# A change to a kernel

A Trainium2 kernel in raw Bass. Each change is traced through the code before it is run; then its result is given, and at the end why.

## The inputs

From the reference program:

~~~python
D_MODEL = 1024
BATCH = 1
SEQ = 512
DEPTH = 1
N_BRANCH = 4
MIX = D_MODEL // 4
ML_HEADS = 4
ML_DH = MIX // ML_HEADS
ML_CHUNK = 64
GLA_HEADS = 4
GLA_DH = MIX // GLA_HEADS
GLA_RANK = 16
GLA_TAU = 16.0
GLA_CHUNK = 16
CONF_WIDTH = 31
SC_WIDTH = 3
FFN_WIDTH = 3
FFN_HIDDEN = ((8 * D_MODEL // 3 + 255) // 256) * 256
EPS = 1e-6
IN_SPLITS = (
    ("ml_q", MIX), ("ml_k", MIX), ("ml_v", MIX), ("ml_o", MIX),
    ("ml_i", ML_HEADS), ("ml_f", ML_HEADS),
    ("gla_q", MIX), ("gla_k", MIX), ("gla_v", MIX), ("gla_r", MIX), ("gla_a", GLA_RANK),
    ("conf", 2 * MIX),
    ("sc", 3 * MIX),
    ("gate", N_BRANCH * D_MODEL),
)
IN_WIDTH = sum(w for _, w in IN_SPLITS)
POOL_WIDTH = D_MODEL // 2
POOL_GROUPS = 4
POOL_GROUP_DIM = POOL_WIDTH // POOL_GROUPS
POOL_WINDOWS = (2, 4, 8, 16)
N_HEADS = 8
HEAD_DIM = 64
ATTN_WIDTH = N_HEADS * HEAD_DIM
ROT_DIM = HEAD_DIM // 4
ROPE_THETA = 500000.0
IDX_HEADS = 8
IDX_DIM = 64
TOPK_MAX = 256
Q_BLOCK = 128
def setup_inputs(seed=0):
    out = dict(first_inputs(seed))
    for name, value in second_inputs(seed + 1).items():
        if name != "x":
            out[name + "_2"] = value
    return out
def setup_inputs(seed=0):
    import zlib
    import numpy as np
    out = dict(_drawn_inputs(seed))
    spreads = {}
    factors = {'tm_post_g': 3.066,
     'cm_post_g': 3.112,
     'ml_i_bias': 64.0,
     'ml_norm_g': 7.443,
     'gla_a_bias': 6.866,
     'gla_norm_g': 6.089,
     'conf_dw_b': 8.0,
     'conf_ln_g': 6.412,
     'conf_ln_b': 34.152,
     'conf_out_b': 25.09,
     'merge_gate_b': 8.0,
     'conv_b_2': 4.422,
     'norm_mix_g_2': 2.955,
     'norm_ffn_g_2': 3.384}
    for name, (base, spread) in spreads.items():
        noise = np.random.default_rng([zlib.crc32(name.encode()), seed]).standard_normal(out[name].shape)
        drawn = base * np.exp(spread * noise) if base else spread * noise
        out[name] = __import__('jax').numpy.asarray(drawn.astype(out[name].dtype))
    for name, factor in factors.items():
        out[name] = (out[name] * factor).astype(out[name].dtype)
    return out
~~~

## The kernel

This version passes the check below. Parts that the changes do not touch are left out, as marked.

~~~python
import numpy as np
import concourse.bass as bass
from concourse import mybir
from contextlib import ExitStack
FP32 = mybir.dt.float32
F32R = mybir.dt.float32r
U32 = mybir.dt.uint32
ALU = mybir.AluOpType
ACT = mybir.ActivationFunctionType
AX = mybir.AxisListType
P = 128
D = 1024
S = 512
KT = D // P
TT = S // P
MIX = D // 4
MT = MIX // P
HD = 64
MH = MIX // HD
GC = 16
NC = S // GC
CPT = P // GC
CONF_W = 31
FF = 2816
FT = FF // P
EPS = 1e-6
NEG = -1.0e30
TAKEN = -3.0e38
TOPK = S // 4
NH2 = 8
POOL_G = 4
# ... lines 32 to 47 left out
COLUMN = {}
# ... lines 49 to 56 left out
CONST_AT = {}
# ... lines 58 to 66 left out
        at, n = CONST_AT[name]
# ... lines 68 to 99 left out
        self.bank, self.n, self.full = bank, n, None
# ... lines 101 to 103 left out
        self.turn = {}
        self.order = []
    def take(self, banks, times=1):
        k = self.turn.get(banks, 0)
        self.turn[banks] = k + 1
        b = banks[k % len(banks)]
        self.used[b] += 1
        t = Tile(b, self.used[b])
        self.used[b] += times - 1
        self.order.append((t, times))
        return t
# ... lines 115 to 120 left out
GEMM, AUX, HOLD = (0, 1, 2, 3), (4, 5, 6), (7,)
GATE_OF = {"y3": "gate3", "y2": "gate2", "y0": "gate0", "y1": "gate1", "yp": "gp", "ya": "ga"}
ORDER = {0: tuple(range(8)), 1: tuple(range(8)), 2: (7, 0, 1, 2, 3, 4, 5, 6), 3: tuple(range(8))}
def program(nc, A, out):
    ctx = ExitStack()
    with ctx:
# ... lines 127 to 129 left out
        def sem(name):
            if name not in sems:
                sems[name] = ctx.enter_context(nc.semaphore(name))
            return sems[name]
# ... lines 134 to 137 left out
        h_hi = sb("h_hi", [P, KT, S], F32R)
        h_lo = sb("h_lo", [P, KT, S], F32R)
        y_hi = sb("y_hi", [P, 4, S], F32R)
# ... lines 141 to 147 left out
        tbuf = sb("tbuf", [P, 2, S])
# ... lines 149 to 153 left out
        bank = [ctx.enter_context(nc.psum_tensor(f"bank{b}", [P, 512], FP32)) for b in range(8)]
# ... lines 155 to 163 left out
        def const(name):
            at, n = CONST_AT[name]
            return cst[:, at:at + n]
        def col(name, i=0, n=1):
            at = COLUMN[name]
            return par[:, at + i:at + i + n]
# ... lines 170 to 172 left out
        gates, merged = area(0, KT, S), area(KT * S, KT, S)
        sc_z, sc_c, sc_acc = area(0, MT, 2 + S), area(1040, MT, S), area(2080, MT, S)
        cf_u, cf_s, cf_acc = area(4096, MT, 30 + S), area(5184, MT, S), area(6208, MT, S)
        R = 2 * KT * S
# ... lines 177 to 187 left out
        ml_v = area(R + 3072, TT, MH * (HD + 1))
# ... lines 189 to 200 left out
        masks = [area(R + 6144 + P * (qt * (qt + 1) // 2), (qt + 1) * P) for qt in range(TT)]
        at_s, at_pt, pool_w = area(R + 7424, 2, S), area(R + 8448, 2, S), area(R + 7424, POOL_G, P)
        o_tok, gain_final = area(0, TT, D), area(FT * S + 4 * S, D)
        c_act, ml_gt, ml_mt, ml_d, ml_ms = small[:, 0:8], small[:, 48:64], small[:, 64:80], small[:, 96:100], small[:, 100:116]
        one = small[:, 249:250]
        iw_t, at_m, at_sum = small[:, 16:48], small[:, 192:208], small[:, 208:224]
# ... lines 207 to 211 left out
        full = [sem(f"bank_full{b}") for b in range(8)]
        read = [sem(f"bank_read{b}") for b in range(8)]
        def wait_full(eng, t, i=0):
            s, n, step = t.full
            eng.wait_ge(s, n + i * step)
        def wait_read(eng, t, i=0):
            eng.wait_ge(read[t.bank], t.n + i)
# ... lines 219 to 221 left out
        def done(ins, t):
            ins.then_inc(t.full[0], 1)
        def release(ins, t):
            ins.then_inc(read[t.bank], 1)
        class Chain:
            def __init__(self, eng, name):
                self.eng, self.sem, self.n = eng, sem(name), 0
            def tick(self, ins):
                ins.then_inc(self.sem, 1)
                self.n += 1
                return self.n
            def link(self, ins):
                self.eng.wait_ge(self.sem, self.tick(ins))
        U, unit = {}, 0
        for name, n in [("sc", 3), ("conf", 2), ("ifa", 1), ("ml", 4), ("gate3", 4), ("y3", 1), ("gla", 4),
# ... lines 237 to 239 left out
                        ("ga", 4), ("ya", 2), ("wo2", 4), ("up2", FT), ("down2", FT // 2)]:
            U[name] = unit
            unit += n
        N_UNITS = unit
# ... lines 244 to 249 stand in the diff
        def take_all(name):
            T[name] = [tiles.take((b,)) for b in range(8)]
        take("vec", AUX, len(VECTORS))
        take("xT", AUX, KT)
        take("ss0", HOLD)
        take("ada0", AUX)
# ... lines 256 to 268 stand in the diff
        take("gla", GEMM, 8)
        take("gl_z", AUX, MT)
        take("gl_kdT", AUX, MT)
        for t in range(MT):
# ... lines 273 to 289 left out
        take("ss4", HOLD)
        for name, n in (("pool", 4), ("q", 4), ("k", 4), ("v", 4), ("iq", 4), ("ikw", 1)):
            take(name, GEMM, n)
        take("pl", AUX, POOL_G)
# ... lines 294 to 309 stand in the diff
        take("up2", GEMM, 4, FT // 2)
        take_all("down2")
        take("fin", GEMM, 2 * TT)
        for name, per, step in [(n, 2, 1) for n in ("sc", "conf", "ml", "gla", "gate0", "gate1", "gate2", "gate3", "wo", "pool", "q", "k",
                                                    "v", "iq", "gp", "ga", "wo2")] + \
                [("up1", 2, 2), ("up2", 2, 2), ("ifa", 1, 1), ("ikw", 1, 1), ("yp", 4, 1), ("ya", 4, 1)] + \
                [(f"y{b}", 8, 1) for b in range(4)]:
            for n in range(per - 1, len(T[name]), per):
                T[name][n].full = (w_used, U[name] + (n + 1) // per, step)
        for name in ("down1", "down2"):
            T[name][7].full = (w_used, U[name] + FT // 2, 0)
        for n in range(6):
            T[f"ss{n}"][0].full = (sem("sq_used"), KT * (n + 1), 0)
        T["ada0"][0].full, T["ada1"][0].full = (sem("ada_turned"), 8, 0), (sem("ada_turned"), 24, 0)
        tiles.number(full)
        READ_FIRST = (7, 0, 1, 2, 3, 4, 5, 6)
        IN_ORDER = tuple(range(KT))
        block = ctx.enter_context(nc.Block())
        @block.sync
        def _(sp):
# ... lines 330 to 332 left out
            def put(u, dst, src):
                sp.dma_start(dst, src).then_inc(loaded[u % 2], 16)
# ... lines 335 to 464 left out
        def _(act):
            ch = Chain(act, "act_step")
            for g, group in enumerate(VECTORS):
                r = 0
                for name, n in group:
# ... lines 470 to 477 left out
                    act.dma_start(rows_in[r:r + n, g, :], src).then_inc(sem("vec_in"), 16)
# ... lines 479 to 482 left out
            def split(u, i=0, units=0):
                act.wait_ge(loaded[u % 2], loaded_at(u) + (i * 16 if units else 0))
                if u >= 2:
                    act.wait_ge(w_used, u - 1 + i)
                act.activation(w_hi[u % 2][:, :], raw[u % 2][:, :], ACT.Copy).then_inc(hi_done, 1)
# ... lines 488 to 499 left out
            def rsqrt(t, src=None):
                wait_full(act, t)
                ch.link(act.activation(rstd[:, :], bank[t.bank][:, :], ACT.Ln, bias=eps))
                act.activation(rstd[:, :], rstd[:, :], ACT.Exp, scale=-0.5).then_inc(read[t.bank], 1)
            hn = [0]
            def norm_hi(shift=None):
                for c in range(KT):
# ... lines 507 to 509 left out
                    act.activation(h_hi[:, c, :], tbuf[:, c % 2, :], ACT.Identity, bias=b).then_inc(sem("h_hi"), 1)
            def y_split(src, k, n):
                act.wait_ge(sem("y_src"), n)
                act.activation(y_hi[:, k, :], src, ACT.Copy).then_inc(sem("y_hi"), 1)
            def out_of(t, dst, func, **kw):
                wait_full(act, t)
                src = bank[t.bank][:, :]
                if len(dst.shape) == 3:
                    src = src[:, 0:dst.shape[1] * dst.shape[2]].rearrange("p (a b) -> p a b", a=dst.shape[1])
                release(act.activation(dst, src, func, **kw), t)
            def gate_step(name, c, bias, u, used):
                split(u + 1)
                for k in range(2):
                    cc = 2 * c + k
                    if used is not None:
                        wait_read(act, T[used][cc])
                    out_of(T[name][cc], gates[:, cc, :], ACT.Sigmoid, **({} if bias is None else {"bias": col("merge_gate_b", bias + cc)}))
            wait_read(act, T["vec"][0])
            act.activation(c_act, col("c", 0, KT), ACT.Silu).then_inc(sem("c_act"), 1)
# ... lines 529 to 554 left out
            u = U["ml"]
            for k, (dst, func, scale) in enumerate(((ml_q, ACT.Copy, LOWER), (ml_k, ACT.Copy, 1.0), (None, None, None),
                                                    (ml_o, ACT.Sigmoid, 1.0))):
                split(u + k + 1)
# ... lines 559 to 572 stand in the diff
                h, j = divmod(n, TT)
                N = S - j * P
                wait_full(act, T["ml_d"][n])
                if n >= 2:
# ... lines 577 to 587 stand in the diff
                y_split(ml_q[:, k, :], k, 3 + k)
            u = U["gla"]
            act.wait_ge(sem("y_lo"), 6)
            for k, (dst, func, scale) in enumerate(((gl_q, ACT.Copy, LOWER), (gl_k, ACT.Copy, 1.0), (None, None, None),
# ... lines 592 to 596 left out
            for c in range(MT):
# ... lines 598 to 601 left out
                act.activation(gl_e[:, c, :], gl_e[:, c, :], ACT.Ln, bias=1.0).then_inc(sem("gl_ln"), 1)
            TAU = 1.0 / 16.0
            for c in range(MT):
# ... lines 605 to 612 left out
                act.activation(gl_a[:, c * NC:(c + 1) * NC], gl_bs[:, c, GC - 1::GC], ACT.Exp, scale=TAU).then_inc(sem("gl_exp"), 1)
# ... lines 614 to 641 left out
            def merged_hi(n):
                for c in range(KT):
                    act.wait_ge(sem("added"), KT * n + c + 1)
                    act.activation(h_hi[:, c, :], merged[:, c, :], ACT.Copy).then_inc(sem("h_hi"), 1)
            def keep_and_square(name, order):
                for c in order:
# ... lines 648 to 652 left out
                    act.activation(sq[:, n % 2, :], bank[t.bank][:, :], ACT.Square).then_inc(read[t.bank], 1)
# ... lines 654 to 662 left out
            def ffn(n, taps, bias):
                up, down = U["up" + n], U["down" + n]
                with act.Fori(0, FT // 2) as i:
                    for k in range(2):
                        split(up + k + 1, i * 2, 2)
                        act.wait_ge(sem("hid" + n), i * 2 + 1)
                        for part in range(2):
# ... lines 670 to 675 left out
                            act.activation(cbuf[:, k, part, :], bank[t.bank][:, :], ACT.Identity,
                                           scale=par[:, bass.ds(i * 2 + at, 1)], **kw).then_inc(sem("center" + n), 1)
                        wait_read(act, T["up" + n][2 * k], i)
                        act.activation(cbuf[:, k, 0, :], cbuf[:, k, 0, :], ACT.Silu).then_inc(sem("silu" + n), 1)
                def part_hi(d, i=0, at=None):
# ... lines 681 to 684 left out
                    act.activation(y_hi[:, k:k + 2, :].rearrange("p a b -> p (a b)"), work[:, bass.ds(i * (2 * S) + d * 2 * S, 2 * S)],
                                   ACT.Copy).then_inc(sem("down_hi" + n), 1)
# ... lines 687 to 711 left out
            for g in range(POOL_G):
                t = T["pl"][g]
                wait_full(act, t)
                act.activation(y_hi[:, g, :], bank[t.bank][:, :], ACT.Identity, scale=col("pool_scale_2", g)).then_inc(sem("y_hi"), 1)
# ... lines 716 to 742 left out
            def indexer(qt):
                N = (qt + 1) * P
# ... lines 745 to 756 left out
            indexer(2)
            for c in range(2, 4):
                gate_step("gp", c, None, U["gp"] + c, None)
# ... lines 760 to 790 stand in the diff
            squares(3)
            rsqrt(T["ss5"][0])
            norm_hi()
            ffn("2", ("conv_w_2/0", "conv_w_2/1", "conv_w_2/2"), "conv_b_2")
            for tt in range(TT):
                for k in range(2):
                    t = T["fin"][2 * tt + k]
                    wait_full(act, t)
                    act.activation(tbuf[:, k, :], bank[t.bank][:, :], ACT.Square,
                                   accum_out=fin_s[:, 2 * tt + k:2 * tt + k + 1]).then_inc(sem("fin_sq"), 1)
# ... lines 801 to 803 left out
                act.activation(r, r, ACT.Exp, scale=-0.5).then_inc(sem("fin_rstd"), 1)
        @block.tensor
        def _(pe):
            def weights_ready(u, i=0):
                pe.wait_ge(parted[u % 2], u // 2 + 1 + i)
            def three(dst, u, at, n, hi, lo, first, last):
                s = u % 2
                pe.matmul(dst, w_hi[s][:, at:at + n], hi, start=first, stop=False)
                pe.matmul(dst, w_hi[s][:, at:at + n], lo, start=False, stop=False)
                return pe.matmul(dst, w_lo[s][:, at:at + n], hi, start=False, stop=last)
# ... lines 814 to 818 left out
            def ada_columns(t, n, first):
                if n == first:
                    wait_free(pe, t)
                pe.wait_ge(sem("ada_summed"), n + 1)
                for k in range(2):
                    at = 2 * (n - first) + k
# ... lines 825 to 831 stand in the diff
                    wait_free(pe, t, j)
# ... lines 833 to 842 stand in the diff
                    wait_free(pe, t)
                    for m in range(2):
                        for k in range(KT):
                            tok = slice((2 * n + m) * P, (2 * n + m + 1) * P)
                            mm = three_v(bank[t.bank][:, m * 256:(m + 1) * 256], u, k * 256, 256, h_hi[:, k, tok], h_lo[:, k, tok],
                                         k == 0, k == KT - 1)
                    done(mm, t)
            def turn(t, parts):
                wait_free(pe, t)
                for at, src in parts:
                    r, n = src.shape[0], src.shape[1]
                    mm = pe.transpose(bank[t.bank][0:n, at:at + r], src, ident[0:r, 0:r])
                done(mm, t)
            sn = [0]
            def mean_square(t, banks=None, cs=range(KT)):
                if cs[0] == 0:
                    wait_free(pe, t)
                for c in cs:
# ... lines 861 to 866 left out
                    mm = pe.matmul(bank[t.bank][:, :], const("ones_d"), sq[:, n % 2, :], start=c == 0, stop=c == KT - 1)
                    mm.then_inc(sem("sq_used"), 1)
# ... lines 869 to 881 left out
            u = U["sc"]
            for k in range(3):
                column_unit(u + k, T["sc"][2 * k:2 * k + 2], fresh=k == 0)
# ... lines 885 to 902 stand in the diff
                wait_free(pe, t)
                pe.matmul(bank[t.bank][:, 0:N], const("sel")[0:MH, h * P:(h + 1) * P], ml_nm[0:MH, j * P:S], start=True, stop=False)
                done(pe.matmul(bank[t.bank][:, 0:P], ident, const("causal_st"), start=False, stop=True), t)
                t = T["ml_qk"][n]
                wait_free(pe, t)
                done(pe.matmul(bank[t.bank][:, 0:N], ml_k[lo:lo + HD, h // 2, j * P:(j + 1) * P], ml_q[lo:lo + HD, h // 2, j * P:S],
                               start=True, stop=True), t)
            def ml_values(h):
                t = T["ml_n"][h]
                wait_free(pe, t)
                for i in range(TT):
                    wait_read(pe, T["ml_qk"][h * TT + i])
                    for j in range(i + 1):
                        mm = pe.matmul(bank[t.bank][:, i * (HD + 1):(i + 1) * (HD + 1)], ml_p[:, h % 2, j, i * P:(i + 1) * P],
                                       ml_v[:, j, h * (HD + 1):(h + 1) * (HD + 1)], start=j == 0, stop=j == i)
                done(mm, t)
            for c in range(2):
# ... lines 920 to 929 stand in the diff
            def gate_units(name):
                for c in range(4):
                    column_unit(U[name] + c, T[name][2 * c:2 * c + 2])
# ... lines 933 to 939 stand in the diff
            for c in range(MT):
                t = T["gl_z"][c]
                wait_free(pe, t)
# ... lines 943 to 946 left out
            for c in range(MT):
                wait_read(pe, T["gl_kdT"][c])
                for j in range(TT):
# ... lines 950 to 953 left out
                    for hh in range(2):
                        mm = pe.matmul(bank[t.bank][hh * HD:(hh + 1) * HD, :], gl_kdt[:, c, j * P + hh * HD:j * P + (hh + 1) * HD],
# ... lines 956 to 959 left out
                for hh in range(2):
                    n, rows = 2 * c + hh, slice(hh * HD, (hh + 1) * HD)
# ... lines 962 to 964 left out
                    for j in range(TT):
                        mm = pe.matmul(bank[t.bank][:, j * P:(j + 1) * P], gl_k[rows, c, j * P:(j + 1) * P],
# ... lines 967 to 970 left out
                    for j in range(TT):
                        mm = pe.matmul(bank[o.bank][rows, j * P:(j + 1) * P], gl_v[:, j, h * HD:(h + 1) * HD], gl_at[:, j, :],
                                       start=j == 0, stop=False, skip_group_check=True)
                    mm.then_inc(sem("gl_at_used"), 1)
                    pe.wait_ge(sem("gl_state"), c + 1)
                    for k in range(1, NC):
                        mm = pe.matmul(bank[o.bank][rows, k * GC:(k + 1) * GC], gl_u[rows, :, k - 1], gl_q[rows, c, k * GC:(k + 1) * GC],
# ... lines 978 to 1002 left out
            def ffn(n):
# ... lines 1004 to 1010 left out
                def down_unit(d, i=0, first=False, last=False):
# ... lines 1012 to 1024 left out
                    if not last:
                        mm.then_inc(w_used, 1)
# ... lines 1027 to 1067 left out
            def indexer(qt):
                pe.wait_ge(sem("roped"), 13)
                for h in range(NH2):
                    t, lo = T["idx"][(qt - 1) * NH2 + h], (h % 2) * HD
# ... lines 1072 to 1074 left out
            def gate_two(name, c0, c1):
                for c in range(c0, c1):
                    column_unit(U[name] + c, T[name][2 * c:2 * c + 2])
# ... lines 1078 to 1080 left out
            indexer(1)
            gate_two("gp", 0, 2)
            indexer(2)
            gate_two("gp", 2, 4)
# ... lines 1085 to 1103 stand in the diff
                    wait_free(pe, o)
                for kb in range(qt + 1):
# ... lines 1106 to 1120 stand in the diff
                column_unit(U["wo2"] + c, T["wo2"][2 * c:2 * c + 2], fresh=c == 0)
            mean_square(T["ss5"][0])
            ffn("2")
            for tt in range(TT):
# ... lines 1125 to 1129 left out
        def _(dve):
            ch = Chain(dve, "dve_step")
            def lo(u, i=0):
# ... lines 1133 to 1136 left out
            def norm_lo(ss, gains, shift=None):
                wait_read(dve, T[ss][0])
                for c in range(KT + 1):
# ... lines 1140 to 1144 left out
                    if c:
                        k = c - 1
                        hn[0] += 1
                        dve.wait_ge(sem("h_hi"), hn[0])
# ... lines 1149 to 1152 left out
            def y_lo_of(src, k, n):
                dve.wait_ge(sem("y_hi"), n)
                dve.tensor_tensor(y_lo[:, k, :], src, y_hi[:, k, :].bitcast(FP32), ALU.subtract).then_inc(sem("y_lo"), 1)
# ... lines 1156 to 1165 left out
            def ada_sum(n, unit):
                dve.wait_ge(sem(f"ada_in{n % 8}"), 16 * (n // 8 + 1))
                ch.link(dve.tensor_scalar(unit[:, 0, :], unit[:, 0, :], c_act[:, 0:1], None, ALU.mult))
                for k in range(1, KT):
                    ins = dve.scalar_tensor_tensor(out=unit[:, 0, :], in0=unit[:, k, :], scalar=c_act[:, k:k + 1], in1=unit[:, 0, :],
# ... lines 1171 to 1173 left out
                ins.then_inc(sem("ada_summed"), 1)
# ... lines 1175 to 1220 left out
            def conf_taps(a, b):
                for tap in range(a, b):
                    for c in range(2):
                        dve.wait_ge(ch.sem, ch.n - 1)
# ... lines 1225 to 1230 stand in the diff
            ch.tick(dve.memset(r(5), 1.0))
            ch.link(dve.tensor_scalar(r(3), r(1), 0.0, None, ALU.min))
            ch.link(dve.tensor_tensor(r(3), r(3), r(2), ALU.subtract))
            ch.link(dve.tensor_tensor_scan(r(1), r(5), r(3), 0.0, ALU.mult, ALU.add))
            ch.link(dve.tensor_tensor(r(4), r(0), r(1), ALU.subtract))
            ch.link(dve.tensor_tensor_scan(nm, r(4), r(4), 0.0, ALU.max, ALU.max))
# ... lines 1237 to 1257 stand in the diff
                ins = dve.tensor_tensor(cf_acc[:, c, :], cf_acc[:, c, :], bank[t.bank][:, :], ALU.subtract)
                ins.then_inc(sem("cf_centered"), 1)
            dve.wait_ge(sem("cf_centered"), 2)
            dve.nop().then_inc(read[t.bank], 1)
            wait_read(dve, T["cf_var"][0])
# ... lines 1263 to 1270 stand in the diff
            ins.then_inc(sem("ml_cols"), 1)
            dve.wait_ge(sem("ml_cols"), 1)
            dve.nop().then_inc(read[t.bank], 1)
            def ml_weights(h, j):
                n, N = h * TT + j, S - j * P
                wait_read(dve, T["ml_d"][n])
                wait_full(dve, T["ml_qk"][n])
                release(dve.tensor_tensor(ml_p[:, h % 2, j, j * P:S], bank[T["ml_qk"][n].bank][:, 0:N], tbuf[:, n % 2, 0:N], ALU.mult),
                        T["ml_qk"][n])
            def ml_divide(h):
                t = T["ml_n"][h]
                wait_full(dve, t)
                v = bank[t.bank][:, 0:TT * (HD + 1)].rearrange("p (i e) -> p i e", i=TT)
                ch.link(dve.tensor_scalar(ml_d, v[:, :, HD], -1.0, None, ALU.mult))
                ch.link(dve.tensor_tensor(ml_d, v[:, :, HD], ml_d, ALU.max))
                ch.link(dve.tensor_tensor(ml_d, ml_d, ml_mt[:, h:16:MH], ALU.max))
                ch.link(dve.reciprocal(ml_d, ml_d))
                release(dve.tensor_tensor(ml_h[:, :, h * HD:(h + 1) * HD], v[:, :, 0:HD], ml_d.unsqueeze(2).broadcast_to([P, TT, HD]),
                                          ALU.mult), t)
            dve.wait_ge(sem("ml_floor"), 1)
# ... lines 1291 to 1297 stand in the diff
            h2 = ml_p[:, 0, 0:2, :].rearrange("p a (b e) -> p (a b) e", e=HD)
            ch.link(dve.tensor_tensor(h2, hv, hv, ALU.mult))
            dve.tensor_reduce(ml_ms, h2, AX.X, ALU.add).then_inc(sem("ml_ms"), 1)
            dve.wait_ge(sem("ml_rs"), 1)
            dve.tensor_tensor(hv, hv, ml_ms.unsqueeze(2).broadcast_to([P, TT * MH, HD]), ALU.mult).then_inc(sem("ml_normed"), 1)
            for c in range(MT):
                t = T["ml_hT"][c]
                wait_full(dve, t)
                wait_read(dve, T["ml"][6 + c])
# ... lines 1307 to 1313 left out
            def add(t, c):
                wait_read(dve, t)
                gn[0] += 1
                dve.tensor_tensor(merged[:, c, :], merged[:, c, :], product(c), ALU.add).then_inc(sem("added"), 1)
            def gated(name, bias=None, first=False):
# ... lines 1319 to 1325 stand in the diff
                    ins = dve.scalar_tensor_tensor(out=dst, in0=bank[t.bank][:, :], scalar=0.0 if bias is None else col(bias, c),
                                                   in1=gates[:, c, :], op0=ALU.add, op1=ALU.mult)
                    release(ins, t)
                    if not first and c:
# ... lines 1330 to 1335 stand in the diff
            u = U["gla"]
            for k in range(4):
                if k == 2:
                    for c in range(2):
# ... lines 1340 to 1355 left out
            for c in range(MT):
# ... lines 1357 to 1359 left out
                ins = dve.tensor_tensor(gl_k[:, c, :], gl_k[:, c, :], gl_e[:, 1, :], ALU.mult)
                ins.then_inc(sem("gl_ks"), 1)
# ... lines 1362 to 1406 left out
            def merged_lo():
                for c in range(KT):
                    hn[0] += 1
                    dve.wait_ge(sem("h_hi"), hn[0])
                    dve.tensor_tensor(h_lo[:, c, :], merged[:, c, :], h_hi[:, c, :].bitcast(FP32), ALU.subtract).then_inc(sem("h_ready"), 1)
# ... lines 1412 to 1488 left out
            for g in range(POOL_G):
                t = T["pl"][g]
                wait_full(dve, t)
                dve.wait_ge(sem("y_hi"), 8 + g + 1)
                ins = dve.scalar_tensor_tensor(out=y_lo[:, g, :], in0=bank[t.bank][:, :], scalar=col("pool_scale_2", g),
                                               in1=y_hi[:, g, :].bitcast(FP32), op0=ALU.mult, op1=ALU.subtract)
                ins.then_inc(sem("y_lo"), 1)
# ... lines 1496 to 1498 left out
            def rope(dst):
# ... lines 1500 to 1505 left out
                dve.tensor_tensor(dst, dst, tbuf[:, n % 2, :], ALU.add).then_inc(sem("roped"), 1)
# ... lines 1507 to 1523 left out
            def indexer(qt):
                N = (qt + 1) * P
                acc = sq[:, qt % 2, 0:N]
                for h in range(NH2):
# ... lines 1528 to 1530 left out
                    if h == 0:
                        ins = dve.tensor_scalar(acc, tbuf[:, n % 2, 0:N], w, None, ALU.mult)
                    else:
                        ins = dve.scalar_tensor_tensor(out=acc, in0=tbuf[:, n % 2, 0:N], scalar=w, in1=acc, op0=ALU.mult, op1=ALU.add)
                    ins.then_inc(sem("idx_used"), 1)
# ... lines 1536 to 1538 left out
            def top_rounds(qt, a, b):
                N = (qt + 1) * P
                acc = sq[:, qt % 2, 0:N]
                for _ in range(a, b):
                    ch.link(dve.max(best, acc))
                    ch.link(dve.match_replace(out=acc, in_to_replace=best, in_values=acc, imm_value=TAKEN))
                if b == TOPK // 8:
                    ch.link(dve.tensor_scalar(masks[qt], acc, 0.5 * TAKEN, NEG, ALU.is_gt, ALU.mult))
            ch.link(dve.tensor_copy(masks[0], const("causal_qk")))
            indexer(1)
            for c in range(2):
                top_rounds(1, 8 * c, 8 * c + 8)
            indexer(2)
            for c in range(2):
# ... lines 1553 to 1582 stand in the diff
                dve.tensor_tensor(y_lo[:, :, tok], bank[t.bank][:, :].rearrange("p (a b) -> p a b", a=4), y_hi[:, :, tok].bitcast(FP32),
# ... lines 1584 to 1591 stand in the diff
                for k in range(2):
                    t = T["wo2"][2 * c + k]
                    wait_full(dve, t)
                    dve.tensor_tensor(x[:, 2 * c + k, :], bank[t.bank][:, :], x[:, 2 * c + k, :], ALU.add).then_inc(sem("x_ready"), 1)
# ... lines 1596 to 1599 left out
            for c in range(KT):
                t = T["down2"][c]
                wait_full(dve, t)
                dve.tensor_tensor(x[:, c, :], bank[t.bank][:, :], x[:, c, :], ALU.add).then_inc(sem("x_ready"), 1)
# ... lines 1604 to 1637 left out
~~~

## The check

Each version is built for the chip and then run in the instruction-level simulator with its race detector on. The run must end, and the outputs must be finite and agree with the reference within bounds. A version can fail by a data race, a semaphore race, a deadlock, NaN or inf, wrong values, a read of memory that it has not written, or a refusal by the build. The simulator fills memory that was never written with NaN and refuses most reads of bytes that still belong to an earlier tile. The race detector takes semaphore waits and drains, with what follows from them, as order. Queue order serves between TensorE's matmuls and transposes, except in the row-tile case below; on another engine it does not order a compute instruction's write after an earlier compute instruction's read, whatever the distance. It also counts as data races, when nothing orders them, two engines on one PSUM bank and 32-partition quadrant, reads included; two matmuls from different row tiles of one tiling mode into one bank and quadrant; and two Pool instructions in which different Q7 cores both read or both write the same 16 partitions, the cores being counted from each operand's start partition. A wait on an engine's compute instruction covers its earlier compute instructions. Most reads of SBUF or PSUM bytes last written under another tensor's name are refused, padding included.

## Change 1, to the kernel above

~~~diff
--- before.py
+++ after.py
@@ -244,6 +244,13 @@
         IFA = U["ifa"]
         def loaded_at(u):
             return 32 * (u // 2 + 1) + (16 if u >= IFA and (u - IFA) % 2 == 0 else 0)
+        GATE3_AFTER = {1: 0, 3: 1, 5: 2, 7: 3, 9: 4, 13: 5}
+        HEADS = TT * NH2
+        def out_step(n):
+            qt = (n - NH2 - 3) // NH2
+            return qt if n >= NH2 + 3 and (n - NH2 - 3) % NH2 == 0 else None
+        def ga_step(n):
+            return n // 2 if n < 16 and n % 2 else None
         tiles, T = Tiles(), {}
         def take(name, banks, n=1, times=1):
             T.setdefault(name, []).extend(tiles.take(banks, times) for _ in range(n))
@@ -256,13 +263,15 @@
         for name, n in (("sc", 6), ("conf", 4), ("ifa", 1), ("ml", 8)):
             take(name, GEMM, n)
         take("cf_mu", AUX)
+        take("ml_cols", AUX)
         take("cf_var", AUX)
-        take("ml_cols", AUX)
         for h in range(MH):
             for j in range(TT):
-                take("ml_d", AUX)
-                take("ml_qk", AUX)
-            take("ml_n", AUX)
+                take("ml_d", AUX + HOLD)
+                take("ml_qk", AUX + HOLD)
+                if h and j == 1:
+                    take("ml_n", AUX + HOLD)
+        take("ml_n", AUX + HOLD)
         take("ml_hT", AUX, MT)
         take("gate3", GEMM, 8)
         take("y3", GEMM, 8)
@@ -294,16 +303,17 @@
         take("rope", AUX, 13)
         take("iwT", AUX)
         take("idx", AUX, 3 * NH2)
-        for name in ("gp", "yp", "ga"):
+        for name in ("gp", "yp"):
             take(name, GEMM, 8)
-        for qt in range(TT):
-            for h in range(NH2 + 1):
-                if h < NH2:
-                    take("s", AUX)
-                if h:
-                    take("pt", AUX)
-            take("o", HOLD)
-            take("oT", AUX)
+        take("ga", GEMM[:3], 8)
+        take("o", HOLD + GEMM[3:], TT)
+        for n in range(HEADS + 4):
+            if n < HEADS:
+                take("s", AUX)
+            if 1 <= n <= HEADS:
+                take("pt", AUX)
+            if out_step(n) is not None:
+                take("oT", AUX)
         take("ya", GEMM, 8)
         take("wo2", GEMM, 8)
         take("ss5", HOLD)
@@ -559,14 +569,17 @@
                 if dst is not None:
                     for c in range(2):
                         out_of(T["ml"][2 * k + c], dst[:, c, :], func, scale=scale)
-            for c in range(2):
-                act.wait_ge(sem("cf_centered"), c + 1)
-                act.activation(cf_s[:, c, :], cf_acc[:, c, :], ACT.Square).then_inc(sem("cf_sq"), 1)
+                if k == 2:
+                    for c in range(2):
+                        act.wait_ge(sem("cf_centered"), c + 1)
+                        act.activation(cf_s[:, c, :], cf_acc[:, c, :], ACT.Square).then_inc(sem("cf_sq"), 1)
             rsqrt(T["cf_var"][0])
-            for c in range(2):
-                act.wait_ge(sem("cf_scaled"), c + 1)
-                ch.link(act.activation(cf_acc[:, c, :], cf_acc[:, c, :], ACT.Silu, bias=col("conf_ln_b", c)))
-                act.activation(y_hi[:, 2 + c, :], cf_acc[:, c, :], ACT.Copy).then_inc(sem("y_hi"), 1)
+            def raw_gate(name, cc, bias=None):
+                out_of(T[name][cc], gates[:, cc, :], ACT.Identity, **({} if bias is None else {"bias": col("merge_gate_b", bias + cc)}))
+            def open_gates(name):
+                for cc in range(KT):
+                    wait_read(act, T[name][cc])
+                    act.activation(gates[:, cc, :], gates[:, cc, :], ACT.Sigmoid).then_inc(sem(f"{name}_open"), 1)
             act.wait_ge(sem("ml_cols"), 1)
             act.activation(ml_mt, ml_mt, ACT.Exp, scale=-1.0).then_inc(sem("ml_floor"), 1)
             for n in range(MH * TT):
@@ -577,11 +590,21 @@
                     wait_read(act, T["ml_qk"][n - 2])
                 release(act.activation(tbuf[:, n % 2, 0:N], bank[T["ml_d"][n].bank][:, 0:N], ACT.Exp,
                                        bias=ml_gt[:, j * MH + h:j * MH + h + 1]), T["ml_d"][n])
+                if GATE3_AFTER.get(n, 1) % 2 == 0:
+                    split(U["gate3"] + GATE3_AFTER[n] // 2 + 1)
+                if n - 2 in GATE3_AFTER:
+                    raw_gate("gate3", GATE3_AFTER[n - 2], 3 * KT)
+            split(U["gate3"] + 4)
             act.wait_ge(sem("ml_ms"), 1)
             ch.link(act.activation(ml_ms, ml_ms, ACT.Ln, scale=1.0 / HD, bias=eps))
             act.activation(ml_ms, ml_ms, ACT.Exp, scale=-0.5).then_inc(sem("ml_rs"), 1)
-            for c in range(4):
-                gate_step("gate3", c, 3 * KT, U["gate3"] + c, None)
+            for cc in (6, 7):
+                raw_gate("gate3", cc, 3 * KT)
+            open_gates("gate3")
+            for c in range(2):
+                act.wait_ge(sem("cf_scaled"), c + 1)
+                ch.link(act.activation(cf_acc[:, c, :], cf_acc[:, c, :], ACT.Silu, bias=col("conf_ln_b", c)))
+                act.activation(y_hi[:, 2 + c, :], cf_acc[:, c, :], ACT.Copy).then_inc(sem("y_hi"), 1)
             split(U["y3"] + 1)
             act.wait_ge(w_used, U["y3"] + 1)
             for k in range(2):
@@ -760,31 +783,37 @@
             indexer(3)
             for c in range(2):
                 split(U["yp"] + c + 1)
-            for c in range(4):
-                gate_step("ga", c, None, U["ga"] + c, "yp")
-            def attention(qt):
-                N = (qt + 1) * P
-                for h in range(NH2 + 1):
-                    if h < NH2:
-                        n = qt * NH2 + h
-                        act.wait_ge(sem("at_max"), n + 1)
-                        act.activation(at_s[:, n % 2, 0:N], at_s[:, n % 2, 0:N], ACT.Exp, bias=at_m[:, n % 16:n % 16 + 1],
-                                       accum_out=at_sum[:, n % 16:n % 16 + 1]).then_inc(sem("at_exp"), 1)
-                    if h:
-                        n = qt * NH2 + h - 1
-                        t = T["pt"][n]
-                        wait_full(act, t)
-                        if n >= 2:
-                            act.wait_ge(sem("at_pv"), n - 1)
-                        release(act.activation(at_pt[:, n % 2, 0:N], bank[t.bank][:, 0:N], ACT.Copy), t)
-                t = T["oT"][qt]
+            def at_exponentials(n):
+                N = (n // NH2 + 1) * P
+                act.wait_ge(sem("at_max"), n + 1)
+                act.activation(at_s[:, n % 2, 0:N], at_s[:, n % 2, 0:N], ACT.Exp, bias=at_m[:, n % 16:n % 16 + 1],
+                               accum_out=at_sum[:, n % 16:n % 16 + 1]).then_inc(sem("at_exp"), 1)
+            def at_turned(n):
+                N, t = (n // NH2 + 1) * P, T["pt"][n]
                 wait_full(act, t)
-                act.activation(y_hi[:, :, qt * P:(qt + 1) * P], bank[t.bank][:, :].rearrange("p (a b) -> p a b", a=4), ACT.Copy)\
-                    .then_inc(sem("y_hi"), 1)
-            for qt in range(TT):
-                attention(qt)
-            for c in range(2):
-                split(U["ya"] + c + 1)
+                if n >= 2:
+                    act.wait_ge(sem("at_pv"), n - 1)
+                release(act.activation(at_pt[:, n % 2, 0:N], bank[t.bank][:, 0:N], ACT.Copy), t)
+            for n in range(HEADS + 4):
+                if n < HEADS:
+                    at_exponentials(n)
+                if 1 <= n <= HEADS:
+                    at_turned(n - 1)
+                if n and ga_step(n - 1) is not None:
+                    cc = ga_step(n - 1)
+                    wait_read(act, T["yp"][cc])
+                    raw_gate("ga", cc)
+                if ga_step(n) is not None and ga_step(n) % 2 == 0:
+                    split(U["ga"] + ga_step(n) // 2 + 1)
+                if out_step(n) is not None:
+                    qt = out_step(n)
+                    t = T["oT"][qt]
+                    wait_full(act, t)
+                    act.activation(y_hi[:, :, qt * P:(qt + 1) * P], bank[t.bank][:, :].rearrange("p (a b) -> p a b", a=4), ACT.Copy)\
+                        .then_inc(sem("y_hi"), 1)
+            split(U["ya"] + 1)
+            open_gates("ga")
+            split(U["ya"] + 2)
             merged_hi(3)
             for c in range(4):
                 split(U["wo2"] + c + 1)
@@ -825,7 +854,7 @@
                     mm = pe.matmul(bank[t.bank][:, at:at + 1], ada_place(n)[:, 0, k * P:(k + 1) * P], one, start=True, stop=True)
                 mm.then_inc(sem("ada_turned"), 1)
             hseen = [0]
-            def column_unit(u, tl, kt=KT, hi=h_hi, lo=h_lo, i=0, j=0, rows=P, fresh=False):
+            def column_unit(u, tl, kt=KT, hi=h_hi, lo=h_lo, i=0, j=0, rows=P, fresh=False, at=0):
                 weights_ready(u, j)
                 C = UNIT // kt
                 for n, t in enumerate(tl):
@@ -833,10 +862,12 @@
                     for k in range(kt):
                         if fresh and n == 0:
                             pe.wait_ge(sem("h_ready"), hseen[0] + k + 1)
-                        mm = three(bank[t.bank][0:rows, :], u, k * C + n * P, rows, hi[:, k, :], lo[:, k, :], k == 0, k == kt - 1)
+                        mm = three(bank[t.bank][0:rows, :], u, k * C + (at + n) * P, rows, hi[:, k, :], lo[:, k, :], k == 0, k == kt - 1)
                     done(mm, t)
                 if fresh:
                     hseen[0] += kt
+            def column_tile(name, n):
+                column_unit(U[name] + n // 2, [T[name][n]], at=n % 2)
             def token_unit(u, tl):
                 weights_ready(u)
                 for n, t in enumerate(tl):
@@ -885,18 +916,19 @@
             for k in range(2):
                 column_unit(U["conf"] + k, T["conf"][2 * k:2 * k + 2])
             column_unit(IFA, T["ifa"])
-            for k in range(4):
+            for k in range(3):
                 (token_unit if k == 2 else column_unit)(U["ml"] + k, T["ml"][2 * k:2 * k + 2])
-            for name, s_name in (("cf_mu", "cf_conv"), ("cf_var", "cf_sq")):
-                t = T[name][0]
+            def conformer_mean(t, src, there):
                 wait_free(pe, t)
                 for c in range(MT):
-                    pe.wait_ge(sem(s_name), c + 1)
-                    mm = pe.matmul(bank[t.bank][:, :], const("ones_mix"), (cf_acc if name == "cf_mu" else cf_s)[:, c, :],
-                                   start=c == 0, stop=c == MT - 1)
+                    pe.wait_ge(there, c + 1)
+                    mm = pe.matmul(bank[t.bank][:, :], const("ones_mix"), src[:, c, :], start=c == 0, stop=c == MT - 1)
                 done(mm, t)
+            conformer_mean(T["cf_mu"][0], cf_acc, sem("cf_conv"))
             pe.wait_ge(sem("ml_gates"), 1)
             turn(T["ml_cols"][0], [(r * 16 + j * MH, ml_rows[0:MH, 4 + r, j * P:(j + 1) * P]) for r in range(2) for j in range(TT)])
+            column_unit(U["ml"] + 3, T["ml"][6:8])
+            conformer_mean(T["cf_var"][0], cf_s, sem("cf_sq"))
             def ml_scores(h, j):
                 n = h * TT + j
                 t, N, lo = T["ml_d"][n], S - j * P, (h % 2) * HD
@@ -920,10 +952,16 @@
                 wait_read(pe, T["ml"][c])
                 wait_read(pe, T["ml"][2 + c])
                 wait_read(pe, T["ml"][4 + c])
-            for h in range(MH):
-                for j in range(TT):
-                    ml_scores(h, j)
-                ml_values(h)
+            for n in range(MH * TT):
+                h, j = divmod(n, TT)
+                ml_scores(h, j)
+                if h and j == 1:
+                    ml_values(h - 1)
+                if n in GATE3_AFTER:
+                    column_tile("gate3", GATE3_AFTER[n])
+            ml_values(MH - 1)
+            for cc in (6, 7):
+                column_tile("gate3", cc)
             pe.wait_ge(sem("ml_normed"), 1)
             for c in range(MT):
                 turn(T["ml_hT"][c], [(i * P, ml_h[:, i, c * P:(c + 1) * P]) for i in range(TT)])
@@ -933,7 +971,6 @@
             def branch_unit(name, k0, n):
                 pe.wait_ge(sem("y_lo"), n)
                 column_unit(U[name], T[name], 2, y_hi[:, k0:k0 + 2, :], y_lo[:, k0:k0 + 2, :])
-            gate_units("gate3")
             branch_unit("y3", 0, 2)
             for k in range(4):
                 (token_unit if k == 2 else column_unit)(U["gla"] + k, T["gla"][2 * k:2 * k + 2])
@@ -1085,19 +1122,19 @@
             indexer(3)
             pe.wait_ge(sem("y_lo"), 8 + POOL_G)
             proj_units("yp")
-            gate_two("ga", 0, 4)
-            def scores(qt, h):
-                n, lo = qt * NH2 + h, (h % 2) * HD
+            def scores(n):
+                qt, h = divmod(n, NH2)
+                lo = (h % 2) * HD
                 t = T["s"][n]
                 wait_free(pe, t)
                 done(pe.matmul(bank[t.bank][:, 0:(qt + 1) * P], at_q[lo:lo + HD, h // 2, qt * P:(qt + 1) * P],
                                at_k[lo:lo + HD, h // 2, 0:(qt + 1) * P], start=True, stop=True), t)
-            def turn_weights(qt, h):
-                n = qt * NH2 + h
+            def turn_weights(n):
+                qt = n // NH2
                 pe.wait_ge(sem("at_exp"), n + 1)
                 turn(T["pt"][n], [(kb * P, at_s[:, n % 2, kb * P:(kb + 1) * P]) for kb in range(qt + 1)])
-            def weigh_values(qt, h):
-                n = qt * NH2 + h
+            def weigh_values(n):
+                qt, h = divmod(n, NH2)
                 wait_read(pe, T["pt"][n])
                 o = T["o"][qt]
                 if h == 0:
@@ -1106,15 +1143,19 @@
                     mm = pe.matmul(bank[o.bank][:, h * HD:(h + 1) * HD], at_pt[:, n % 2, kb * P:(kb + 1) * P],
                                    at_v[:, kb, h * HD:(h + 1) * HD], start=kb == 0, stop=kb == qt)
                 mm.then_inc(sem("at_pv"), 1)
-            for qt in range(TT):
-                for h in range(NH2 + 1):
-                    if h < NH2:
-                        scores(qt, h)
-                    if h:
-                        turn_weights(qt, h - 1)
-                        weigh_values(qt, h - 1)
-                pe.wait_ge(sem("o_scaled"), qt + 1)
-                turn(T["oT"][qt], [(c * P, tbuf[:, 0, c * P:(c + 1) * P]) for c in range(4)])
+            for n in range(HEADS + 4):
+                if n < HEADS:
+                    scores(n)
+                if 1 <= n <= HEADS:
+                    turn_weights(n - 1)
+                if 2 <= n <= HEADS + 1:
+                    weigh_values(n - 2)
+                if ga_step(n) is not None:
+                    column_tile("ga", ga_step(n))
+                if out_step(n) is not None:
+                    qt = out_step(n)
+                    pe.wait_ge(sem("o_scaled"), qt + 1)
+                    turn(T["oT"][qt], [(c * P, tbuf[:, qt % 2, c * P:(c + 1) * P]) for c in range(4)])
             pe.wait_ge(sem("y_lo"), 8 + POOL_G + TT)
             proj_units("ya")
             for c in range(4):
@@ -1225,6 +1266,8 @@
                         ins = dve.scalar_tensor_tensor(out=cf_acc[:, c, :], in0=cf_u[:, c, tap:tap + S], scalar=col("conf_dw_w", tap * MT + c),
                                                        in1=cf_acc[:, c, :], op0=ALU.mult, op1=ALU.add)
                         ch.tick(ins)
+            TAPS_FIRST = 12
+            conf_taps(1, TAPS_FIRST)
             r = lambda k: ml_rows[0:MH, k, :]
             nm = ml_nm[0:MH, :]
             wait_read(dve, T["ifa"][0])
@@ -1237,21 +1280,18 @@
             ch.link(dve.tensor_tensor(r(5), r(1), nm, ALU.add))
             ch.link(dve.tensor_scalar(nm, nm, -1.0, None, ALU.mult))
             dve.nop().then_inc(sem("ml_gates"), 1)
-            cuts = [1, 9, 17, 25, 31]
-            for k in range(4):
-                if k == 2:
-                    ch.tick(dve.memset(ml_v.rearrange("p j (h e) -> p (j h) e", h=MH)[:, :, HD:HD + 1], 1.0))
-                    for c in range(2):
-                        t = T["ml"][4 + c]
-                        wait_full(dve, t)
-                        for m in range(2):
-                            ins = dve.tensor_copy(ml_v[:, 2 * c + m, :].rearrange("p (h e) -> p h e", h=MH)[:, :, 0:HD],
-                                                  bank[t.bank][:, m * 256:(m + 1) * 256].rearrange("p (h e) -> p h e", h=MH))
-                        release(ins, t)
-                conf_taps(cuts[k], cuts[k + 1])
+            conf_taps(TAPS_FIRST, CONF_W)
             dve.wait_ge(ch.sem, ch.n)
             for c in range(2):
                 dve.nop().then_inc(sem("cf_conv"), 1)
+            ch.tick(dve.memset(ml_v.rearrange("p j (h e) -> p (j h) e", h=MH)[:, :, HD:HD + 1], 1.0))
+            for c in range(2):
+                t = T["ml"][4 + c]
+                wait_full(dve, t)
+                for m in range(2):
+                    ins = dve.tensor_copy(ml_v[:, 2 * c + m, :].rearrange("p (h e) -> p h e", h=MH)[:, :, 0:HD],
+                                          bank[t.bank][:, m * 256:(m + 1) * 256].rearrange("p (h e) -> p h e", h=MH))
+                release(ins, t)
             t = T["cf_mu"][0]
             wait_full(dve, t)
             for c in range(2):
@@ -1263,8 +1303,6 @@
             for c in range(2):
                 dve.scalar_tensor_tensor(out=cf_acc[:, c, :], in0=cf_acc[:, c, :], scalar=col("conf_ln_g", c), in1=rstd[:, :],
                                          op0=ALU.mult, op1=ALU.mult).then_inc(sem("cf_scaled"), 1)
-            for k in range(2):
-                y_lo_of(cf_acc[:, k, :], 2 + k, 3 + k)
             t = T["ml_cols"][0]
             wait_full(dve, t)
             ins = dve.tensor_copy(small[:, 48:80], bank[t.bank][:, 0:32])
@@ -1291,7 +1329,9 @@
             for h in range(MH):
                 for j in range(TT):
                     ml_weights(h, j)
-                ml_divide(h)
+                    if h and j == 1:
+                        ml_divide(h - 1)
+            ml_divide(MH - 1)
             for h in range(MH):
                 wait_read(dve, T["ml_n"][h])
             hv = ml_h[:, :, :].rearrange("p i (h e) -> p (i h) e", h=MH)
@@ -1319,7 +1359,10 @@
                 for c in range(KT):
                     t = T[name][c]
                     wait_full(dve, t)
-                    wait_read(dve, T[GATE_OF[name]][c])
+                    if GATE_OF[name] in ("gate3", "ga"):
+                        dve.wait_ge(sem(f"{GATE_OF[name]}_open"), c + 1)
+                    else:
+                        wait_read(dve, T[GATE_OF[name]][c])
                     dst = merged[:, c, :] if first else product(c)
                     if not first and gn[0] >= 2:
                         dve.wait_ge(sem("added"), gn[0] - 1)
@@ -1330,6 +1373,8 @@
                         add(T[name][c - 1], c - 1)
                 if not first:
                     add(T[name][KT - 1], KT - 1)
+            for k in range(2):
+                y_lo_of(cf_acc[:, k, :], 2 + k, 3 + k)
             gated("y3", first=True)
             for k in range(2):
                 y_lo_of(ml_q[:, k, :], k, 5 + k)
@@ -1553,30 +1598,29 @@
                 top_rounds(2, 8 * c, 8 * c + 8)
             indexer(3)
             gated("yp", first=True)
-            for c in range(4):
-                top_rounds(3, 4 * c, 4 * c + 4)
-            def attention(qt):
+            def at_maximum(n):
+                qt = n // NH2
                 N = (qt + 1) * P
-                for h in range(NH2):
-                    n = qt * NH2 + h
-                    t, m = T["s"][n], at_m[:, n % 16:n % 16 + 1]
-                    wait_full(dve, t)
-                    if n >= 2:
-                        wait_full(dve, T["pt"][n - 2])
-                    release(dve.tensor_tensor_reduce(at_s[:, n % 2, 0:N], bank[t.bank][:, 0:N], masks[qt], 1.0, 4.0 * NEG, ALU.add, ALU.max, m), t)
-                    wait_read(dve, t)
-                    dve.tensor_scalar(m, m, -1.0, None, ALU.mult).then_inc(sem("at_max"), 1)
+                t, m = T["s"][n], at_m[:, n % 16:n % 16 + 1]
+                wait_full(dve, t)
+                if n >= 2:
+                    wait_full(dve, T["pt"][n - 2])
+                release(dve.tensor_tensor_reduce(at_s[:, n % 2, 0:N], bank[t.bank][:, 0:N], masks[qt], 1.0, 4.0 * NEG, ALU.add, ALU.max, m), t)
+                wait_read(dve, t)
+                dve.tensor_scalar(m, m, -1.0, None, ALU.mult).then_inc(sem("at_max"), 1)
+            def at_scaled(qt):
                 t = T["o"][qt]
                 dve.wait_ge(sem("at_pv"), (qt + 1) * NH2)
                 s = at_sum[:, (qt % 2) * NH2:(qt % 2) * NH2 + NH2]
                 ch.link(dve.reciprocal(s, s))
-                if qt:
-                    wait_full(dve, T["oT"][qt - 1])
-                ins = dve.tensor_tensor(tbuf[:, 0, :].rearrange("p (h e) -> p h e", h=NH2), bank[t.bank][:, :].rearrange("p (h e) -> p h e", h=NH2),
+                if qt >= 2:
+                    wait_full(dve, T["oT"][qt - 2])
+                ins = dve.tensor_tensor(tbuf[:, qt % 2, :].rearrange("p (h e) -> p h e", h=NH2), bank[t.bank][:, :].rearrange("p (h e) -> p h e", h=NH2),
                                         s.unsqueeze(2).broadcast_to([P, NH2, HD]), ALU.mult)
                 release(ins, t)
                 wait_read(dve, t)
                 dve.nop().then_inc(sem("o_scaled"), 1)
+            def at_lo(qt):
                 t = T["oT"][qt]
                 dve.wait_ge(sem("y_hi"), 8 + POOL_G + qt + 1)
                 tok = slice(qt * P, (qt + 1) * P)
@@ -1584,8 +1628,15 @@
                                   ALU.subtract).then_inc(sem("y_lo"), 1)
                 dve.wait_ge(sem("y_lo"), 8 + POOL_G + qt + 1)
                 dve.nop().then_inc(read[t.bank], 1)
-            for qt in range(TT):
-                attention(qt)
+            for n in range(HEADS + 4):
+                if n < HEADS:
+                    at_maximum(n)
+                if n < TOPK // 8:
+                    top_rounds(3, n, n + 1)
+                if out_step(n + 2) is not None:
+                    at_scaled(out_step(n + 2))
+                if out_step(n) is not None:
+                    at_lo(out_step(n))
             gated("ya")
             merged_lo()
             for c in range(4):
~~~

### Trace

**1. Hunks in order.**
- Helpers: `GATE3_AFTER` maps n to gate3 tiles 0–5; `HEADS`=32; `out_step` is 0–3 at n=11, 19, 27, 35; `ga_step` is 0–7 at odd n<16.
- Takes: `ml_cols` goes before `cf_var`. `ml_d/ml_qk/ml_n` move to banks (4,5,6,7), with `ml_n` one head late.
- Takes, attention: `ga` on banks (0,1,2), `o` on (7,3), `s/pt/oT` on AUX in a pipelined order.
- ACT: `cf_sq` moves to k==2; gate3 is copied raw, then opened in place; conformer SiLU moves later.
- ACT attention is flattened over n, with ga tiles in between.
- PE: `column_unit` gets `at`; `column_tile` is new; ml unit 3 moves behind `ml_cols`; gate3 and ga are interleaved; scores, turns and values are staggered.
- DVE: taps split 1–11 and 12–30; `ml_v` copy later; conformer `y_lo_of` moved before `gated("y3")`; `ml_divide` one head late; `gate3_open`/`ga_open` waits; attention flattened, `tbuf[:, qt % 2]`.

**2. ML bank order.** Takes per n: d, qk, and `ml_n` after n=5, 9, 13, then a last one. PE runs `ml_scores(h, j)` then `if h and j == 1: ml_values(h - 1)`, the same order. Slots: n=0 takes banks 4,5; n=1 takes 6,7; n=5 takes 6,7; ml_n0 is slot 12, bank 4; the last is slot 35, bank 7. ml_n0 waits for `ml_d[4]`'s release by ACT, which needs `ml_qk[2]` read. It can be met.

**3. Is `ml_p` or `ml_d` overwritten early?** Head h writes `ml_p[:, h % 2]`. Head h-2 was read by `ml_values(h-2)`, and DVE passed its `wait_full(dve, t)` in `ml_divide(h-2)` during head h-1. For the small `ml_d` column block, `ml_qk[7]` (slot 16, bank 4) cannot be written until ml_n0 is released, and `ml_weights` waits on it before `ml_divide(1)`. Slots 25 and 34 do likewise later. Ordered.

**4. Gate3 weights.** ML k=3 splits gate3+0. Loop n=1, 5, 9 split +1, +2, +3; `split(U["gate3"] + 4)` follows. At n=5 the wait is for gate3's first unit, finished by tile 1 at PE n=3. After the loop it is for unit +2, finished at n=13. ACT reads tile m two steps after PE issues it, and tiles 6 and 7 after the loop. No cycle appears. The in-place sigmoid waits for its own release through `wait_read(act, T[name][cc])`, and DVE waits for `gate3_open`.

**5. Does `merged` destroy `cf_acc` before the moved read?** `cf_acc` is 6208–7231; `merged` c=4 begins at 4096+2048=6144. DVE queue order does not order a write after a read. However, PE's y3[4] reuses y3[0]'s bank and waits for DVE's release of y3[0], which comes after both `y_lo_of`. `wait_full` on y3[4] therefore carries the order. c=0..3 end at 6144 and do not touch `cf_acc`.

**6. Conformer order.** PE goes cf_mu, ml_cols, ml unit 3, cf_var; the takes have cf_mu, ml_cols, cf_var in the same order. ACT splits ml+3 before it waits on `cf_centered`, so unit 3 is not blocked. `conf_taps(1, TAPS_FIRST)` waits on `ch.n - 1`; whether tap 0 ticks that chain stands in lines left out, so nothing is concluded from it.

**7. Attention pipeline.** At PE trip n: `scores(n)`, turn n-1, values n-2. `at_maximum(n)` waits for pt[n-2], turned at trip n-1. `at_turned(m)` waits for `at_pv` ≥ m-1, which is values m-2, issued at trip m. `top_rounds(3, ...)` ends at n=15 and `masks[3]` is first read at n=24. `at_scaled(0)` comes at n=9 with `at_pv` ≥ 8, met at PE trip 9. `at_scaled(3)` comes at n=33, inside 36 trips. `tbuf` reuse waits for `oT[qt - 2]`. Ga splits: n=1, 5, 9, 13 give ga+1..ga+3 and ya+0, then ya+1 and wo2's first. All of these can be met.

**8. What does `o` do to bank numbering?** o0..o3 get banks 7, 3, 7, 3. Reads are counted: `release(ins, t)` in `at_scaled` raises `read[3]` twice. Fullness differs. A tile with no preset gets its full count from `tiles.number(full)`; presets are printed for the GEMM names, `ss`, `ada` and `down[7]`. There is none for `o`. The values code ends `mm.then_inc(sem("at_pv"), 1)`, with no `done(mm, t)`, so `full[3]` never rises for o1 and o3.

**9. Could `number` skip them?** Its body is left out. A `Tile` is built from a bank and a count with `full = None`, and `order` stores only `(t, times)`. An `o` tile looks the same there as an `s` tile, which does use `done`. Whatever the body, it has no name by which to omit `o`. The printed lines therefore point to o1 and o3 each taking one number on bank 3.

**10. Who waits on bank 3 afterwards?** Before the change `o` was on HOLD alone. What followed on bank 7 was ss5, preset to `sq_used`, and `down2[7]`, preset to `w_used`, so the phantom counts harmed nobody. On bank 3 now come ya, wo2, up2, `down2[3]` and fin. If the rotation stands at 0 when ya is taken, the bank-3 tiles of ya (3, 7), wo2 (3, 7) and up2 (3) are all preset; lines left out hold part of that rotation. `take_all("down2")` gives `down2[3]` bank 3 in any case, and only index 7 is preset.

**11. The wait.** Let N be `down2[3]`'s number. Real increments by then reach at most N-2. DVE runs `wait_full(dve, t)` for c=3 and blocks. The remaining bank-3 increments come from fin, which PE issues on the final `x`. That `x` needs c=3..7 added by this DVE queue. Nothing else raises `bank_full3`, so it hangs for ever. If the rotation puts an unpreset ya or wo2 tile on bank 3, the stall comes sooner, of the same kind.

**12. Weighing.** The ML half and the staggered attention close on printed waits. The tap start rests on unseen lines. The bank-3 fault lies on every schedule: two tiles counted as filling the bank signal only `at_pv`. The forecast is a deadlock, at the latest at the second down projection's fourth tile. The remaining doubt is the unseen body of `number`.

Verdict before the run: it deadlocks (chance of passing: 14 in 100).

### Result

The version deadlocked.

~~~text
DeadlockException: Deadlock detected!
simulate(): machine quiescent with 18 timeline(s) still parked — deadlock:
  Core 0: PE waits for DVE, DVE waits for PE.
  The program has branches, so an instruction said to be still to come may never run.
  Core 0: PE is stuck at I-7611 (EventSemaphore, just before kernel.py:885): x_
~~~

## Trying a fix

Steps 8 to 11 found it. The cut `x_` is likely `x_ready`: PE is stuck before line 885, `turn`'s transpose, so likely at `fin`, while DVE waits for `down2[3]`. The `o` tiles must be preset to `at_pv`, eight per tile, as `done` never fills them.

~~~diff
--- before.py
+++ after.py
@@ -332,4 +332,6 @@
             T[f"ss{n}"][0].full = (sem("sq_used"), KT * (n + 1), 0)
         T["ada0"][0].full, T["ada1"][0].full = (sem("ada_turned"), 8, 0), (sem("ada_turned"), 24, 0)
+        for n in range(TT):
+            T["o"][n].full = (sem("at_pv"), NH2 * (n + 1), 0)
         tiles.number(full)
         READ_FIRST = (7, 0, 1, 2, 3, 4, 5, 6)
~~~

Tiles preset to `w_used` or `sq_used` never raise `bank_full`, so `number` must already leave preset tiles out of its count; `o1` and `o3` then drop out of bank 3 and `down2[3]` asks for a count that PE reaches. `at_pv` is 8 per `o` tile, the value that `at_scaled` awaits. The read counts stay as they are. The run likely passed attention before it stopped, so what remains is a race or a wrong value that the deadlock hid. Chance of passing: 82 in 100.

The patched version passed the check.

The pass confirms that presetting the four `o` tiles removes the deadlock; it does not identify `x_`, whose reading as `x_ready` at `fin` leans on left-out lines, as does how `number` skips presets. The patch cures the fault, adds no wait and gives up nothing; it was not run on a chip. "The `o` tiles must be preset" is too strong: one `bank_full` increment per tile, once its last product in `weigh_values` is done, would also serve.

## Why change 1 failed

The rule is the code's own: a tile that takes a number in a bank's full count needs a writer that raises that count, or a preset wait in its place, if its own full wait or that of a later tile on the bank is taken from that count. Before the change `o` sat on bank 7 alone, where the later tiles `ss5` and `down2[7]` have preset waits, so nobody read the inflated numbers. A chip would be harmed too: the Trainium skill's "Debugging Trainium Hangs" lists unsatisfiable semaphore waits as a cause.

The trace in hindsight. The forecast was right. Steps 8 to 11 decided it and hold, as do the slots of step 2 (12 and 35), the slot of step 3 (16), and the splits and trips of steps 4 and 7. Step 9 rested on the left-out body of `number`; the patched version, which only gives the `o` tiles a preset, passes and bears its reading out. Step 10 left the rotation open. Step 11 took the `fin` wait from left-out lines; the stall fits `down2` rather than the sooner one at `ya` or `wo2`, though the message does not settle it. Step 6's doubt about the tap chain is settled only so far as the patched version keeps those lines and passes.

To carry over. When a tile moves to another PSUM bank in a scheme that numbers fillings per bank, check that its writer raises that bank's full semaphore or that it has a preset wait, then look at the later numbered tiles on the new bank.
